# A change to a kernel

A Trainium2 kernel in Tile for eight cores. Each change is traced through the code before it is run; then its result is given, and at the end why.

## The inputs

From the reference program:

~~~python
D_MODEL = 1024
BATCH = 1
SEQ = 2048
DEPTH = 1
HEAD_DIM = 64
A_Q_HEADS = 8
A_KV_HEADS = 2
A_GROUP = A_Q_HEADS // A_KV_HEADS
B_HEADS = 4
B_V_DIM = 2 * HEAD_DIM
A_Q = A_Q_HEADS * HEAD_DIM
A_KV = A_KV_HEADS * HEAD_DIM
B_QK = B_HEADS * 2 * HEAD_DIM
B_V = B_HEADS * B_V_DIM
MIX_WIDTH = A_Q + B_V
IN_WIDTH = A_Q + 2 * A_KV + 2 * B_QK + B_V
D_FF = 4 * D_MODEL
GRID_W = 64
ROPE_THETA = 10000.0
REL_BUCKETS = 32
REL_MAX_DIST = 128
Q_BLOCK = 128
EPS = 1e-6
kernel_name = "hymba_style_gqa_diffattn_encoder_layer"
_drawn_inputs = setup_float32
def setup_float32(seed: int = 0) -> dict:
    key = jax.random.key(0)
    ks = jax.random.split(key, 20)
    f32 = jnp.float32
    nrm = lambda k, shape, s: jax.random.normal(k, shape, f32) * s
    return {
        "x": nrm(ks[0], (BATCH, SEQ, D_MODEL), 1.0),
        "attn_norm_g": 1.0 + nrm(ks[1], (DEPTH, D_MODEL), 0.05),
        "w_in": nrm(ks[2], (DEPTH, D_MODEL, IN_WIDTH), D_MODEL ** -0.5),
        "a_q_norm_g": 1.0 + nrm(ks[3], (DEPTH, HEAD_DIM), 0.05),
        "a_k_norm_g": 1.0 + nrm(ks[4], (DEPTH, HEAD_DIM), 0.05),
        "b_q_norm_g": 1.0 + nrm(ks[5], (DEPTH, HEAD_DIM), 0.05),
        "b_k_norm_g": 1.0 + nrm(ks[6], (DEPTH, HEAD_DIM), 0.05),
        "lambda_q1": nrm(ks[7], (DEPTH, HEAD_DIM), 0.1),
        "lambda_k1": nrm(ks[8], (DEPTH, HEAD_DIM), 0.1),
        "lambda_q2": nrm(ks[9], (DEPTH, HEAD_DIM), 0.1),
        "lambda_k2": nrm(ks[10], (DEPTH, HEAD_DIM), 0.1),
        "b_subln_g": 1.0 + nrm(ks[11], (DEPTH, B_V_DIM), 0.05),
        "rel_bias": nrm(ks[12], (REL_BUCKETS, B_HEADS), 0.5),
        "w_out": nrm(ks[13], (DEPTH, MIX_WIDTH, D_MODEL), MIX_WIDTH ** -0.5),
        "mlp_norm_g": 1.0 + nrm(ks[14], (DEPTH, D_MODEL), 0.05),
        "w_up": nrm(ks[15], (DEPTH, D_MODEL, D_FF), D_MODEL ** -0.5),
        "w_down": nrm(ks[16], (DEPTH, D_FF, D_MODEL), D_FF ** -0.5),
    }
def setup_float32(seed=0):
    import zlib
    import numpy as np
    out = dict(_drawn_inputs(seed))
    spreads = {}
    factors = {'a_q_norm_g': 8.0,
     'a_k_norm_g': 8.0,
     'lambda_k1': 23.44,
     'lambda_q2': 31.866,
     'lambda_k2': 53.156,
     'lambda_q1': 8.0}
    for name, (base, spread) in spreads.items():
        noise = np.random.default_rng([zlib.crc32(name.encode()), seed]).standard_normal(out[name].shape)
        drawn = base * np.exp(spread * noise) if base else spread * noise
        out[name] = __import__('jax').numpy.asarray(drawn.astype(out[name].dtype))
    for name, factor in factors.items():
        out[name] = (out[name] * factor).astype(out[name].dtype)
    return out
def setup_inputs():
    return {k: jnp.asarray(v).astype(jnp.bfloat16) for k, v in setup_float32(0).items()}
~~~

## The kernel

This version passes the check below. Parts that the changes do not touch are left out, as marked.

~~~python
import math
from contextlib import ExitStack
import numpy as np
import ml_dtypes
import concourse.bass as bass
from concourse import mybir
F32 = mybir.dt.float32
BF = mybir.dt.bfloat16
FH = mybir.dt.float16
ACT = mybir.ActivationFunctionType
ALU = mybir.AluOpType
AX = mybir.AxisListType
EPS = 1e-6
LAMBDA_INIT = 0.8 - 0.6 * math.exp(0.0)
GROUPS = [list(range(8))]
def input_shard_spec():
    return {"x": (None, ("core_a", "core_b", "hbm"), None)}
def _rope_tables():
    half = 32
    inv = (1.0 / (np.float32(10000.0) ** (np.arange(0, half, 2, dtype=np.float32) / np.float32(half)))).astype(np.float32)
    pos = np.arange(2048)
    ar = (pos // 64).astype(np.float32)[:, None] * inv[None, :]
    ac = (pos % 64).astype(np.float32)[:, None] * inv[None, :]
    cr, sr, cc, sc = np.cos(ar), np.sin(ar), np.cos(ac), np.sin(ac)
    c = np.concatenate([cr, cr, cc, cc], axis=1)
    s = np.concatenate([-sr, sr, -sc, sc], axis=1)
    return np.concatenate([c, s], axis=1).astype(np.float32)
def _bucket(rel):
    n = np.abs(rel)
    edges = np.array([12, 16, 23, 32, 46, 64, 91])
    large = 8 + (n[..., None] >= edges).sum(-1)
    return (rel > 0) * 16 + np.where(n < 8, n, np.minimum(large, 15))
# ... lines 33 to 45 left out
def _consts():
    c = np.zeros((128, 256), np.float32)
    c[:, 0:128] = np.eye(128)
    c[:, 128:256] = np.eye(128)[::-1]
    return c.astype(ml_dtypes.bfloat16)
def kernel(tc, ins, outs):
    nc = tc.nc
    out = outs[0]
    E_ = mybir.EngineType
    PE = E_.PE
# ... lines 56 to 64 left out
    w_d = nc.dram_tensor("bias_line", [4, 1024], BF)
    es = ExitStack()
    P0 = es.enter_context(tc.sbuf_pool(name="P0", bufs=1))
    Ws = ExitStack()
    W = Ws.enter_context(tc.sbuf_pool(name="W", bufs=1, side="right"))
    KVs = ExitStack()
    KV = KVs.enter_context(tc.sbuf_pool(name="KV", bufs=1))
    INs = ExitStack()
    IN = INs.enter_context(tc.sbuf_pool(name="IN", bufs=1, side="right"))
    TM = INs.enter_context(tc.sbuf_pool(name="TM", bufs=1, side="right"))
    PS = es.enter_context(tc.psum_pool(name="PS", bufs=3))
    def b2(name, dt=F32):
        return PS.tile([128, 2, 512] if dt == F32 else [128, 2, 1024], dt, name=name, tag="b2")
    def po(name, dt=F32):
        return PS.tile([128, 2, 512] if dt == F32 else [128, 2, 1024], dt, name=name, tag="o", bufs=1)
    warm = P0.tile([128, 1], F32, name="warm")
    nc.vector.memset(warm[:], 0.0)
    x_sb = P0.tile([128, 2, 1024], BF, name="x_sb")
    xv = ins["x"][0].rearrange("(t p) d -> p t d", p=128)
    w_in = ins["w_in"][0].rearrange("(c p) n -> p c n", p=128)
    cons = P0.tile([128, 256], BF, name="cons")
    gT = IN.tile([16, 128], BF, name="gT")
    w_kva = IN.tile([128, 8, 256], BF, name="w_kva")
    w_qa = IN.tile([128, 8, 512], BF, name="w_qa")
    w_kb = IN.tile([128, 8, 512], BF, name="w_kb")
    w_vb = IN.tile([128, 8, 512], BF, name="w_vb")
    w_qb = IN.tile([128, 8, 512], BF, name="w_qb")
    rope = IN.tile([128, 2, 128], F32, name="rope")
    oneh = IN.tile([32, 1032], BF, name="oneh")
    gb = KV.tile([128, 2, 64], BF, name="gb")
    g2 = KV.tile([128, 2], BF, name="g2")
    lamv = KV.tile([128, 4, 64], BF, name="lamv")
    subg = KV.tile([128, 128], BF, name="subg")
    rb = KV.tile([32, 4], BF, name="rb")
    rb0 = KV.tile([128, 4], BF, name="rb0")
    pro = ExitStack()
    pro.enter_context(tc.manual_schedule(engines={E_.SP, E_.Activation, E_.Pool, E_.DVE, E_.PE}))
    nc.sync.dma_start(out=x_sb[:, 0, :], in_=xv[:, 0, :])
    nc.scalar.dma_start(out=x_sb[:, 1, :], in_=xv[:, 1, :])
    nc.gpsimd.dma_start(out=cons[:], in_=cons_d[:, :])
    nc.scalar.activation(out=warm[:], in_=warm[:], func=ACT.Exp)
    nc.sync.dma_start(out=gT[0:8, :], in_=ins["attn_norm_g"][0].rearrange("(c p) -> c p", p=128))
    nc.sync.dma_start(out=gT[8:16, :], in_=ins["mlp_norm_g"][0].rearrange("(c p) -> c p", p=128))
    nc.sync.dma_start(out=w_kva[:], in_=w_in[:, :, 512:768])
    nc.gpsimd.dma_start(out=gb[:, 1, :], in_=ins["a_k_norm_g"][0].partition_broadcast(128))
    nc.gpsimd.dma_start(out=gb[:, 0, :], in_=ins["a_q_norm_g"][0].partition_broadcast(128))
    nc.gpsimd.dma_start(out=rb[:], in_=ins["rel_bias"][:, :])
    pid_s = nc.sync.partition_id()
# ... lines 113 to 120 left out
    ident = cons[:, 0:128]
    anti = cons[:, 128:256]
    identh = P0.tile([128, 128], FH, name="identh")
    nc.vector.tensor_copy(out=identh[:], in_=ident)
    onesc = P0.tile([128, 1], BF, name="onesc")
    nc.vector.memset(onesc[:], 1.0)
    recvA = KV.tile([128, 8, 516], FH, name="recvA")
    recvB = KV.tile([128, 8, 2056], BF, name="recvB")
    sendA = IN.tile([128, 516], FH, name="sendA")
    sendB = IN.tile([128, 2056], BF, name="sendB")
    vA_s = sendA[:, 256:516].bitcast(BF).rearrange("p (t k e) -> p t k e", t=2, k=2)
    vB_s = sendB[:, 1024:2056].rearrange("p (t h e) -> p t h e", t=2, h=4)
    nc.vector.memset(vA_s[:, :, :, 64:65], 1.0)
    nc.vector.memset(vB_s[:, :, :, 128:129], 1.0)
    qaug = KV.tile([128, 8, 256], FH, name="qaug")
    qpair = KV.tile([128, 4, 256], FH, name="qpair")
    qbT = KV.tile([128, 4, 256], BF, name="qbT")
    kaug = KV.tile([128, 2, 8, 256], FH, name="kaug")
    mpad = KV.tile([128, 2, 66], BF, name="mpad")
    mhalf = KV.tile([128, 16], F32, name="mhalf")
    nc.gpsimd.memset(mhalf[:], -0.5)
    nc.gpsimd.memset(mpad[:], 0.0)
    def rsqrt_pool(ms, n, pool, tag):
        a = pool.tile([128, n], F32, name="rsp_a", tag=tag + "a")
        nc.gpsimd.tensor_scalar(out=a[:], in0=ms, scalar1=EPS, scalar2=None, op0=ALU.add)
        nc.gpsimd.tensor_tensor(out=a[:], in0=a[:], in1=mhalf[:, 0:n], op=ALU.pow)
        return a
    def rsqrt_dve(ms, n, pool, tag, eps=EPS):
        a = pool.tile([128, n], F32, name="rsq_a", tag=tag + "a")
        nc.vector.tensor_scalar(out=a[:], in0=ms, scalar1=eps, scalar2=None, op0=ALU.add)
        h = pool.tile([128, n], F32, name="rsq_h", tag=tag + "h")
        nc.vector.tensor_scalar(out=h[:], in0=a[:], scalar1=-0.5, scalar2=None, op0=ALU.mult)
        y = pool.tile([128, n], F32, name="rsq_y", tag=tag + "y")
# ... lines 154 to 156 left out
        t = pool.tile([128, n], F32, name="rsq_t", tag=tag + "t")
        for _ in range(2):
# ... lines 159 to 162 left out
    gcol = P0.tile([128, 16], F32, name="gcol")
# ... lines 164 to 166 left out
    xT = IN.tile([128, 8, 256], FH, name="xT")
    ssx = TM.tile([128, 2], F32, name="x_ss")
    rx = []
    for tb in range(2):
        junk = TM.tile([128, 1024], BF, name="x_sq%d" % tb, tag="x_sq")
        nc.scalar.activation(
            out=junk[:], in_=x_sb[:, tb, :], func=ACT.Square, scale=1.0 / 32, accum_out=ssx[:, tb:tb + 1]
        )
        rx.append(rsqrt_pool(ssx[:, tb:tb + 1], 1, TM, "x%d" % tb))
    for tb in range(2):
        dg = TM.tile([128, 128], FH, name="dg%d" % tb)
        nc.vector.tensor_scalar(out=dg[:], in0=ident, scalar1=rx[tb][:], scalar2=None, op0=ALU.mult)
        ps = b2("ps_x%d" % tb)
        for c in range(8):
            nc.tensor.matmul(
                ps[:, c // 4, (c % 4) * 128:(c % 4 + 1) * 128], lhsT=x_sb[:, tb, c * 128:(c + 1) * 128], rhs=dg[:],
                start=True, stop=True,
            )
        for q in range(2):
            if tb == 1 and q == 1:
                for c in range(4, 8):
                    nc.scalar.activation(
                        out=xT[:, c, 128:256], in_=ps[:, 1, (c - 4) * 128:(c - 3) * 128], func=ACT.Copy,
                        scale=gcol[:, c:c + 1],
                    )
                continue
            nc.vector.tensor_tensor(
                out=xT[:, q * 4:q * 4 + 4, tb * 128:(tb + 1) * 128],
                in0=ps[:, q, :].rearrange("p (c t) -> p c t", c=4),
                in1=gcol[:, q * 4:q * 4 + 4].unsqueeze(2).to_broadcast([128, 4, 128]),
                op=ALU.mult,
            )
    ropeq = IN.tile([128, 2, 2, 64], FH, name="ropeq")
    ropek = IN.tile([128, 2, 2, 64], FH, name="ropek")
    def fold_rope(tab, gi, scl):
        g = gb[:, gi, :]
        gs = IN.tile([128, 2, 64], F32, name="gs%d" % gi)
        nc.vector.tensor_scalar(out=gs[:, 0, :], in0=g, scalar1=scl, scalar2=None, op0=ALU.mult)
        gv = g.rearrange("p (a b c) -> p a b c", a=2, b=2)
        gw = gs[:, 1, :].rearrange("p (a b c) -> p a b c", a=2, b=2)
        nc.vector.tensor_scalar(out=gw[:, :, 0, :], in0=gv[:, :, 1, :], scalar1=scl, scalar2=None, op0=ALU.mult)
        nc.vector.tensor_scalar(out=gw[:, :, 1, :], in0=gv[:, :, 0, :], scalar1=scl, scalar2=None, op0=ALU.mult)
        nc.vector.tensor_tensor(
            out=tab[:], in0=rope[:].rearrange("p t (a d) -> p t a d", a=2),
            in1=gs[:].unsqueeze(1).to_broadcast([128, 2, 2, 64]), op=ALU.mult
        )
    fold_rope(ropek, 1, 1.0)
    nc.vector.memset(kaug[64:128], 0.0)
    nc.vector.memset(qaug[64:128], 0.0)
    def proj(w, n, name):
        ps = b2(name)
        for tb in range(2):
            for c in range(8):
                nc.tensor.matmul(
                    ps[:, tb, 0:n], lhsT=xT[:, c, tb * 128:(tb + 1) * 128], rhs=w[:, c, 0:n], start=(c == 0), stop=(c == 7)
                )
        return ps
    def hn_sq(src, n, name):
        sq = TM.tile([128, 2, n, 64], F32, name=name + "_sq", tag="sq%d" % n)
        nc.scalar.activation(out=sq[:], in_=src, func=ACT.Square, scale=0.125)
        return sq
    def hn_r(sq, n, name, pool=False):
        ms = TM.tile([128, 2 * n], F32, name=name + "_ms", tag="ms%d" % n)
        nc.vector.tensor_reduce(
            out=ms[:], in_=sq[:].rearrange("p t h d -> p (t h) d"), axis=AX.X, op=ALU.add
        )
        if pool:
            return rsqrt_pool(ms[:], 2 * n, TM, "hp%d" % n)
        return rsqrt_dve(ms[:], 2 * n, TM, "hn%d" % n)
    def hn_xn(src, r, n, name, dt):
        xn = TM.tile([128, 2, n, 64], dt, name=name + "_xn", tag="xn%d%s" % (n, dt))
        rv = r[:].rearrange("p (t h) -> p t h", t=2)
        nc.vector.tensor_tensor(
            out=xn[:], in0=src, in1=rv.unsqueeze(3).to_broadcast([128, 2, n, 64]), op=ALU.mult
        )
        return xn
    def do_rope(xn, tab, n, name):
        t1 = TM.tile([128, 2, n, 64], FH, name=name + "_t1", tag="t1%d" % n)
        t2 = TM.tile([128, 2, n, 64], FH, name=name + "_t2", tag="t2%d" % n)
        if n == 8:
            ob = TM.tile([128, 4, 2, 2, 64], FH, name=name + "_ro", tag="ro%d" % n)
        else:
            ob = TM.tile([128, 2, n, 64], FH, name=name + "_ro", tag="ro%d" % n)
        for tb in range(2):
            nc.vector.tensor_tensor(
                out=t1[:, tb], in0=xn[:, tb], in1=tab[:, tb, 0, :].unsqueeze(1).to_broadcast([128, n, 64]), op=ALU.mult
            )
            xw = xn[:, tb].rearrange("p n (a b c) -> p n a b c", a=2, b=2)
            tv = t2[:, tb].rearrange("p n (a b c) -> p n a b c", a=2, b=2)
            sv = tab[:, tb, 1, :].rearrange("p (a b c) -> p a b c", a=2, b=2)
            for b in range(2):
                nc.vector.tensor_tensor(
                    out=tv[:, :, :, b, :],
                    in0=xw[:, :, :, 1 - b, :],
                    in1=sv[:, :, b, :].unsqueeze(1).to_broadcast([128, n, 2, 16]),
                    op=ALU.mult,
                )
        if n == 8:
            for tb in range(2):
                nc.vector.tensor_tensor(
                    out=ob[:].rearrange("p j t k d -> p t k j d")[:, tb],
                    in0=t1[:, tb].rearrange("p (k j) d -> p k j d", k=2),
                    in1=t2[:, tb].rearrange("p (k j) d -> p k j d", k=2), op=ALU.add
                )
        else:
            nc.vector.tensor_tensor(out=ob[:], in0=t1[:], in1=t2[:], op=ALU.add)
        return ob
    PA = KVs.enter_context(tc.sbuf_pool(name="PA", bufs=2))
    mps = {}
    def a_max(j, u):
        tb, ch = u // 4, u % 4
        if ch == 0:
            mps[j, tb] = PA.tile([128, 2, 4], F32, name="mp", tag="mp")
        mp = mps[j, tb]
        ps = b2("ps_mx")
        for kk in range(2):
            nc.tensor.matmul(
                ps[:, kk, :],
                lhsT=qpair[kk * 64:(kk + 1) * 64, j, tb * 128:(tb + 1) * 128],
                rhs=recvA[kk * 64:(kk + 1) * 64, ch * 2:ch * 2 + 2, 0:256],
                start=True,
                stop=True,
            )
        nc.vector.tensor_reduce(out=mp[:, :, ch], in_=ps[:], axis=AX.X, op=ALU.max)
        if ch == 3:
            nc.vector.tensor_reduce(out=mpad[:, tb, 64:66], in_=mp[:], axis=AX.X, op=ALU.max)
    def a_aug(j):
        ps = b2("ps_mt")
        for tb in range(2):
            nc.tensor.matmul(
                ps[0:66, 0, tb * 128:(tb + 1) * 128], lhsT=mpad[:, tb, :], rhs=ident, start=True, stop=True
            )
        nc.vector.tensor_scalar(
            out=qaug[64:66, :, :].rearrange("p (k j) q -> p k j q", k=2)[:, :, j, :],
            in0=ps[64:66, 0, 0:256].unsqueeze(1).to_broadcast([2, 2, 256]),
            scalar1=-1.0 / 64, scalar2=None, op0=ALU.mult,
        )
    def hv(ps, n):
        return ps[:, :, 0:n * 64].rearrange("p t (h d) -> p t h d", h=n)
    def transpose8(tp, bank, src, idt):
        for tb in range(2):
            xf = src[:, tb].rearrange("p n d -> p (n d)")
            for h in range(4):
                nc.tensor.transpose(
                    tp[:, bank, h * 256 + tb * 128:h * 256 + (tb + 1) * 128], xf[:, h * 128:(h + 1) * 128], idt
                )
    def bias_lines():
        wl = IN.tile([4, 1024], BF, name="wl")
        ps = b2("p_w")
        for i in range(2):
            nc.tensor.matmul(ps[0:4, i, :], lhsT=rb[:], rhs=oneh[:, i * 512:(i + 1) * 512], start=True, stop=True)
        nc.scalar.copy(out=wl[:], in_=ps[0:4].rearrange("p a b -> p (a b)"))
        nc.sync.dma_start(out=w_d[:, :], in_=wl[:])
        rbb = IN.tile([32, 4, 128], BF, name="rbb")
        nc.gpsimd.tensor_copy(out=rbb[:], in_=rb[:].unsqueeze(2).to_broadcast([32, 4, 128]))
        return rbb
    def hankel(start, n):
        v = w_d[:, bass.ds(start, n)]
        return bass.AP(v.tensor, v.offset, [[1, 128], [1024, 4], [1, n]])
    hk = IN.tile([128, 4, 640], BF, name="hk")
    cfar = KV.tile([128, 4, 8], F32, name="cfar")
    ebias = KV.tile([128, 4, 768], BF, name="ebias")
    ncf = KV.tile([128, 4, 3], F32, name="ncf")
    def near_bias(h):
        ps = b2("p_e%d" % h)
        nc.tensor.matmul(ps[:, 0, 0:256], lhsT=anti, rhs=hk[:, h, 384:640], start=True, stop=True)
        nc.tensor.matmul(ps[:, 1, 0:384], lhsT=anti, rhs=hk[:, h, 0:384], start=True, stop=True)
        nc.vector.tensor_scalar(
            out=ncf[:, h, 1:3], in0=ps[:, 0, 127:129], scalar1=-1.0, scalar2=None, op0=ALU.mult
        )
        nc.scalar.activation(out=ebias[:, h, 0:256], in_=ps[:, 1, 128:384], func=ACT.Exp, bias=ncf[:, h, 0:1])
        nc.scalar.activation(out=ebias[:, h, 256:512], in_=ps[:, 1, 0:256], func=ACT.Exp, bias=ncf[:, h, 0:1])
        nc.scalar.activation(out=ebias[:, h, 512:640], in_=ps[:, 0, 0:128], func=ACT.Exp, bias=ncf[:, h, 1:2])
        nc.scalar.activation(out=ebias[:, h, 640:768], in_=ps[:, 0, 128:256], func=ACT.Exp, bias=ncf[:, h, 2:3])
    with tc.collective(replica_groups=GROUPS, shared_outs=[recvA[:], recvB[:]], sems=2) as cc:
# ... lines 342 to 348 left out
        xn = hn_xn(hv(pka, 2), r, 2, "ka", FH)
        kr = do_rope(xn, ropek, 2, "ka")
        tp = po("tp_ka", FH)
        for tb in range(2):
# ... lines 353 to 370 left out
        pkb = proj(w_kb, 512, "p_kb")
        xn = hn_xn(hv(pqa, 8), r, 8, "qa", FH)
        sq = hn_sq(hv(pkb, 8), 8, "kb")
        rk = hn_r(sq, 8, "kb", True)
# ... lines 375 to 377 left out
        for j in range(4):
            for tb in range(2):
                nc.tensor.transpose(
                    tp[:, 0, j * 256 + tb * 128:j * 256 + (tb + 1) * 128],
                    qr[:, j, tb].rearrange("p k d -> p (k d)"), identh[:],
                )
        nc.scalar.copy(out=qpair[:].rearrange("p j t -> p (j t)"), in_=tp[:, 0, :])
        for tb in range(2):
            nc.scalar.copy(out=vB_s[:, tb, :, 0:128], in_=pvb[:, tb].rearrange("p (h e) -> p h e", h=4))
        nc.sync.dma_start(out=kaug[0:64, 1], in_=recvA[64:128, :, 0:256])
        xk = hn_xn(hv(pkb, 8), rk, 8, "kb", BF)
        a_max(0, 0)
        a_max(0, 1)
        tp = po("tp_kb", BF)
        transpose8(tp, 0, xk, ident)
        nc.scalar.copy(out=sendB[:, 0:1024], in_=tp[:, 0, :])
        cc.remote_dma_broadcast_einops(recvB[:], sendB[:], remote_sem=semB, repeat="R p f -> S p R f")
        cc.wait_inc(semB, 16, acquire=[recvB[:]])
    pqb = proj(w_qb, 512, "p_qb")
    sq = hn_sq(hv(pqb, 8), 8, "qb")
    tq = po("tp_qa", FH)
    for h in range(8):
        for tb in range(2):
            nc.tensor.transpose(
                tq[0:64, h // 4, (h % 4) * 256 + tb * 128:(h % 4) * 256 + (tb + 1) * 128],
                qr[:, h % 4, tb, h // 4, :], identh[:],
            )
    nc.scalar.copy(out=qaug[0:64, :, :].rearrange("p h t -> p (h t)"), in_=tq[0:64].rearrange("p a b -> p (a b)"))
    rq = hn_r(sq, 8, "qb", True)
    for u in range(2, 5):
        a_max(0, u)
    xq = hn_xn(hv(pqb, 8), rq, 8, "qb", BF)
    nc.vector.tensor_copy(out=kaug[0:64, 0], in_=recvA[0:64, :, 0:256])
    gqk = KV.tile([128, 1], F32, name="gqk")
    nc.gpsimd.tensor_tensor(out=gqk[:], in0=g2[:, 0:1], in1=g2[:, 1:2], op=ALU.mult)
    nc.gpsimd.tensor_scalar(out=gqk[:], in0=gqk[:], scalar1=0.125, scalar2=None, op0=ALU.mult)
    nc.gpsimd.tensor_scalar(
        out=ncf[:, :, 0], in0=rb0[:], scalar1=-1.0, scalar2=None, op0=ALU.mult
    )
    tp = po("tp_qb", BF)
# ... lines 418 to 421 left out
    for u in range(5, 8):
        a_max(0, u)
    a_aug(0)
    ps = po("p_cf")
    for h in range(4):
        nc.tensor.matmul(ps[:, 0, h * 8:h * 8 + 8], lhsT=rbb[:, h, :], rhs=oneh[:, 1024:1032], start=True, stop=True)
    nc.vector.tensor_copy(out=cfar[:].rearrange("p h r -> p (h r)"), in_=ps[:, 0, 0:32])
    for h in range(4):
        near_bias(h)
    lp = KV.tile([128, 2, 64], F32, name="lp")
    nc.gpsimd.tensor_tensor(out=lp[:], in0=lamv[:, 0:2, :], in1=lamv[:, 2:4, :], op=ALU.mult)
    ls = KV.tile([128, 2], F32, name="ls")
    nc.vector.tensor_reduce(out=ls[:], in_=lp[:], axis=AX.X, op=ALU.add)
    le = KV.tile([128, 2], F32, name="le")
    nc.scalar.activation(out=le[:], in_=ls[:], func=ACT.Exp)
    neglam = KV.tile([128, 1], F32, name="neglam")
    nc.gpsimd.tensor_tensor(out=neglam[:], in0=le[:, 1:2], in1=le[:, 0:1], op=ALU.subtract)
    nc.gpsimd.tensor_scalar(out=neglam[:], in0=neglam[:], scalar1=-LAMBDA_INIT, scalar2=None, op0=ALU.add)
    pro.close()
    INs.close()
    w_up_sb = {}
    w_up = ins["w_up"][0].rearrange("(c p) n -> p c n", p=128)
    def load_up(pool, i, gate=True):
        t = pool.tile([128, 8, 1024], BF, name="w_up_sb%d" % i)
        if gate:
            nc.gpsimd.tensor_copy(out=t[0:1, 0, 0:1], in_=recvB[0:1, 0, 0:1])
        nc.sync.dma_start(out=t[:], in_=w_up[:, :, i * 1024:(i + 1) * 1024])
        w_up_sb[i] = t
    w_out_sb = W.tile([128, 8, 1024], BF, name="w_out_sb")
    nc.gpsimd.tensor_copy(out=w_out_sb[0:1, 0, 0:1], in_=recvB[0:1, 0, 0:1])
    nc.sync.dma_start(out=w_out_sb[:], in_=ins["w_out"][0].rearrange("(c p) n -> p c n", p=128))
    Us = ExitStack()
    U = Us.enter_context(tc.sbuf_pool(name="U", bufs=1, side="right", reuse_waits="tile"))
    load_up(U, 0)
    load_up(U, 1)
    ATs = ExitStack()
    PB = ATs.enter_context(tc.sbuf_pool(name="PB", bufs=2, side="right", reuse_waits="tile"))
    AT = ATs.enter_context(tc.sbuf_pool(name="AT", bufs=1, side="right", reuse_waits="tile"))
    mixed = P0.tile([128, 2, 1024], BF, name="mixed")
    mixA = mixed[:, :, 0:512].rearrange("p t (k j e) -> p t k j e", k=2, j=4)
    pid_v = nc.vector.partition_id()
    s_mid = nc.vector.snap(pid_v)
    s_left = nc.vector.snap((pid_v + 7) % 8)
    s_right = nc.vector.snap((pid_v + 1) % 8)
    ptB = {}
    def b_scores(h, s):
        if s == 0:
            ptB[h] = PB.tile([128, 8, 2, 2, 256], BF, name="ptB", tag="ptB")
        pt = ptB[h]
        st = b2("stB")
        for kt in range(2):
            for c in range(2):
                nc.tensor.matmul(
                    st[:, c, kt * 256:(kt + 1) * 256],
                    lhsT=recvB[c * 64:(c + 1) * 64, s, h * 256 + kt * 128:h * 256 + kt * 128 + 128],
                    rhs=qbT[c * 64:(c + 1) * 64, h, :],
                    start=True,
                    stop=True,
                )
        nc.scalar.activation(
            out=pt[:, s, :, :, :].rearrange("p c k q -> p (c k q)"),
            in_=st[:].rearrange("p c q -> p (c q)"),
            func=ACT.Exp,
            bias=cfar[:, h, s:s + 1],
        )
    def b_fix(h):
        pt = ptB[h]
        def fix(sl, kt0, kt1, q0, q1, e0, e1):
            a = pt[:, bass.ds(sl, 1), :, kt0:kt1, q0:q1].rearrange("p s c k q -> p (s c) (k q)")
            e = ebias[:, h, e0:e1].unsqueeze(1).to_broadcast([128, 2, e1 - e0])
            nc.vector.tensor_tensor(out=a, in0=a, in1=e, op=ALU.mult)
        fix(s_mid, 0, 2, 0, 256, 0, 512)
        fix(s_left, 1, 2, 0, 128, 512, 640)
        fix(s_right, 0, 1, 128, 256, 640, 768)
    started = set()
    uid = [0]
    def acc(o, bank, ap, lhsT, rhs, last):
        key = (uid[0], bank)
        nc.tensor.matmul(
            ap, lhsT=lhsT, rhs=rhs, start=key not in started, stop=last, skip_group_check=True
        )
        started.add(key)
    def b_pv(h, s, o):
        pt = ptB[h]
        for kt in range(2):
            vofs = 1024 + kt * 516 + h * 129
            for i in range(4):
                bank, ofs = (0, i * 129) if i < 3 else (1, 0)
                acc(
                    o, bank, o[:, bank, ofs:ofs + 129], pt[:, s, i // 2, kt, (i % 2) * 128:(i % 2 + 1) * 128],
                    recvB[:, s, vofs:vofs + 129], s == 7 and kt == 1,
                )
    osBs = {}
    def b_evac(h, o):
        os_ = PA.tile([128, 4, 129], F32, name="osB", tag="osB", bufs=1)
        nc.vector.tensor_copy(out=os_[:, 0:3, :], in_=o[:, 0, 0:387].rearrange("p (i e) -> p i e", i=3))
        nc.vector.tensor_copy(out=os_[:, 3, :], in_=o[:, 1, 0:129])
        osBs[h] = os_
    def b_post(h):
        os_ = osBs[h]
        r = PA.tile([128, 4], F32, name="rB", tag="rB")
        nc.vector.reciprocal(out=r[:], in_=os_[:, :, 128])
        nc.vector.tensor_scalar(out=r[:, 2:4], in0=r[:, 2:4], scalar1=neglam[:], scalar2=None, op0=ALU.mult)
        ob = PA.tile([128, 2, 128], F32, name="obB", tag="obB", bufs=1)
        for qb in range(2):
            t = PA.tile([128, 128], F32, name="tB", tag="tB")
            nc.vector.tensor_scalar(out=t[:], in0=os_[:, qb, 0:128], scalar1=r[:, qb:qb + 1], scalar2=None, op0=ALU.mult)
            nc.vector.scalar_tensor_tensor(
                out=ob[:, qb, :], in0=os_[:, 2 + qb, 0:128], scalar=r[:, 2 + qb:3 + qb], in1=t[:], op0=ALU.mult, op1=ALU.add
            )
        yc = PA.tile([128, 2, 128], F32, name="ycB", tag="ycB", bufs=1)
        nc.vector.tensor_scalar(out=yc[:], in0=ob[:], scalar1=-(2.0 ** 72), scalar2=2.0 ** 72, op0=ALU.max, op1=ALU.min)
        sq = PA.tile([128, 2, 128], F32, name="sqB", tag="sqB", bufs=1)
        nc.vector.scalar_tensor_tensor(out=sq[:], in0=yc[:], scalar=2.0 ** -64, in1=yc[:], op0=ALU.mult, op1=ALU.mult)
        ss = PA.tile([128, 2], F32, name="ssB", tag="ssB")
        nc.vector.tensor_reduce(out=ss[:], in_=sq[:], axis=AX.X, op=ALU.add)
        fin = PA.tile([128, 2], F32, name="finB", tag="finB")
        nc.vector.tensor_scalar(
            out=fin[:], in0=ss[:], scalar1=2.0 ** 64, scalar2=1.0 - LAMBDA_INIT, op0=ALU.is_lt, op1=ALU.mult
        )
        ms = PA.tile([128, 2], F32, name="msB", tag="msB")
        nc.vector.tensor_scalar(out=ms[:], in0=ss[:], scalar1=2.0 ** 64, scalar2=2.0 ** 57, op0=ALU.min, op1=ALU.mult)
        nc.vector.tensor_scalar(out=ms[:], in0=ms[:], scalar1=EPS, scalar2=None, op0=ALU.add)
        rr = PA.tile([128, 2], F32, name="rrB", tag="rrB")
        nc.gpsimd.tensor_tensor(out=rr[:], in0=ms[:], in1=mhalf[:, 0:2], op=ALU.pow)
        nc.vector.tensor_tensor(out=rr[:], in0=rr[:], in1=fin[:], op=ALU.mult)
        for qb in range(2):
            nc.vector.scalar_tensor_tensor(
                out=mixed[:, qb, 512 + h * 128:512 + (h + 1) * 128], in0=ob[:, qb, :], scalar=rr[:, qb:qb + 1],
                in1=subg[:], op0=ALU.mult, op1=ALU.mult,
            )
    ptA = {}
    def a_scores(j, u):
        kv, sp = u // 4, u % 4
        h = kv * 4 + j
        st = b2("stA")
        for i in range(4):
            nc.tensor.matmul(
                st[:, i // 2, (i % 2) * 256:(i % 2 + 1) * 256],
                lhsT=kaug[:, kv, sp * 2 + i // 2, (i % 2) * 128:(i % 2 + 1) * 128],
                rhs=qaug[:, h, :],
                start=True,
                stop=True,
            )
        pt = PA.tile([128, 4, 256], BF, name="ptA", tag="ptA", bufs=3)
        nc.scalar.activation(
            out=pt[:].rearrange("p k q -> p (k q)"), in_=st[:].rearrange("p k q -> p (k q)"), func=ACT.Exp
        )
        ptA[j, u] = pt
    def a_pv(j, u, o):
        kv, sp = u // 4, u % 4
        pt = ptA[j, u]
        for i in range(4):
            vofs = 256 + (i % 2) * 130 + kv * 65
            for qb in range(2):
                ofs = 129 + (kv * 2 + qb) * 65
                acc(
                    o, 1, o[:, 1, ofs:ofs + 65], pt[:, i, qb * 128:(qb + 1) * 128],
                    recvA[:, sp * 2 + i // 2, vofs:vofs + 65].bitcast(BF), sp == 3 and i == 3,
                )
    def a_evac(j, o):
        ov = o[:, 1, 129:389].rearrange("p (k t e) -> p t k e", k=2, t=2)
        r = PA.tile([128, 2, 2], F32, name="rA", tag="rA")
        nc.vector.reciprocal(out=r[:], in_=ov[:, :, :, 64])
        nc.vector.tensor_tensor(
            out=mixA[:, :, :, j, :], in0=ov[:, :, :, 0:64], in1=r[:].unsqueeze(3).to_broadcast([128, 2, 2, 64]), op=ALU.mult
        )
    with tc.manual_schedule(engines={PE}):
        o = None
        for st_ in range(6):
            for u in range(8):
                if st_ + 1 < 4:
                    a_max(st_ + 1, u)
                if 1 <= st_ <= 4:
                    b_scores(st_ - 1, u)
                if st_ < 4:
                    a_scores(st_, u)
                sl, ul = (st_, u - 1) if u > 0 else (st_ - 1, 7)
                if ul == 0:
                    o = po("acc")
                    uid[0] += 1
                if sl >= 0:
                    if sl < 4:
                        a_pv(sl, ul, o)
                    if 0 <= sl - 2 < 4:
                        b_pv(sl - 2, ul, o)
                if u == 0 and st_ > 0:
                    if st_ - 1 < 4:
                        a_evac(st_ - 1, o)
                    if st_ >= 3:
                        b_evac(st_ - 3, o)
                        b_post(st_ - 3)
            if 1 <= st_ <= 4:
                b_fix(st_ - 1)
            if st_ + 1 < 4:
                a_aug(st_ + 1)
        b_pv(3, 7, o)
        b_evac(3, o)
        b_post(3)
    ATs.close()
    KVs.close()
    ML = es.enter_context(tc.sbuf_pool(name="ML", bufs=1, reuse_waits="tile"))
    MT = es.enter_context(tc.sbuf_pool(name="MT", bufs=2, reuse_waits="tile"))
    mixT = P0.tile([128, 8, 256], BF, name="mixT")
    hT = ML.tile([128, 8, 256], BF, name="hT")
    sqT = ML.tile([128, 8, 256], BF, name="sqT")
    x1b = ML.tile([128, 8, 256], BF, name="x1b")
    x1 = ML.tile([128, 2, 1024], F32, name="x1")
    xps = [b2("x1T%d" % i) for i in range(2)]
    def xacc(d, c):
        t = xps[d // 4]
        uid[0] = 100 + d // 4
        ap = t[:, (d % 4) // 2, (d % 2) * 256:(d % 2 + 1) * 256]
        if c < 0:
            for tb in range(2):
                acc(t, (d % 4) // 2, ap[:, tb * 128:(tb + 1) * 128], x_sb[:, tb, d * 128:(d + 1) * 128], ident, False)
        else:
            acc(t, (d % 4) // 2, ap, w_out_sb[:, c, d * 128:(d + 1) * 128], mixT[:, c, :], c == 7)
    def mix_t(c0, n):
        tp = b2("tp_mix", BF)
        for c in range(c0, c0 + n):
            for tb in range(2):
                nc.tensor.transpose(
                    tp[:, 0, (c - c0) * 256 + tb * 128:(c - c0) * 256 + (tb + 1) * 128],
                    mixed[:, tb, c * 128:(c + 1) * 128], ident,
                )
        nc.scalar.copy(out=mixT[:, c0:c0 + n, :].rearrange("p c t -> p (c t)"), in_=tp[:, 0, 0:n * 256])
    with tc.manual_schedule(engines={PE}):
        mix_t(0, 4)
        for d in range(8):
            xacc(d, -1)
        for c in range(4):
            for d in range(8):
                xacc(d, c)
        mix_t(4, 3)
        for c in range(4, 7):
            for d in range(8):
                xacc(d, c)
        mix_t(7, 1)
        for d in range(8):
            xacc(d, 7)
    for d in range(8):
        ap = xps[d // 4][:, (d % 4) // 2, (d % 2) * 256:(d % 2 + 1) * 256]
        if d % 2:
            nc.scalar.activation(out=hT[:, d, :], in_=ap, func=ACT.Copy, scale=gcol[:, 8 + d:9 + d])
        else:
            nc.vector.tensor_scalar(out=hT[:, d, :], in0=ap, scalar1=gcol[:, 8 + d:9 + d], scalar2=None, op0=ALU.mult)
    for i in range(2):
        v = xps[i][:].rearrange("p a b -> p (a b)")
# ... lines 671 to 677 left out
    for i in range(4):
        t = ML.tile([128, 8, 1024], BF, name="w_dn%d" % i)
# ... lines 680 to 683 left out
    uT = ML.tile([128, 32, 256], BF, name="uT")
    def up(f4):
        ps = b2("ps_u")
# ... lines 687 to 696 left out
        ur = MT.tile([128, 1024], BF, name="ur", tag="ur")
# ... lines 698 to 701 left out
    r2 = P0.tile([128, 2], F32, name="r2")
    with tc.manual_schedule(engines={PE}):
        up(0)
        up(1)
        ps = po("ps_ss")
        for tb in range(2):
# ... lines 708 to 714 left out
        for tb in range(2):
# ... lines 716 to 722 left out
    ysb = ML.tile([128, 2, 1024], BF, name="ysb")
    Us.close()
    YP = es.enter_context(tc.sbuf_pool(name="YP", bufs=1, side="right", reuse_waits="tile"))
    pieces = [(0, 0, 512), (0, 512, 512), (1, 0, 512), (1, 512, 256), (1, 768, 256)]
    yall = [YP.tile([128, 8, n], BF, name="yall%d" % i) for i, (_, _, n) in enumerate(pieces)]
    with tc.collective(replica_groups=GROUPS, shared_outs=[y[:] for y in yall], sems=len(pieces)) as cc:
        for i, (tb, d0, n) in enumerate(pieces):
# ... lines 730 to 749 left out
~~~

## The check

Each version is built for the chip and then run in the instruction-level simulator with its race detector on. The run must end, and the outputs must be finite and agree with the reference within bounds. A version can fail by a data race, a semaphore race, a deadlock, NaN or inf, wrong values, a read of memory that it has not written, or a refusal by the build. The simulator fills memory that was never written with NaN and refuses most reads of bytes that still belong to an earlier tile. Tile gives a tile its slot at its first write; tiles of one tag take their slots in the order in which the code first writes them, while other ready work may be reordered; a deadlock over slots is found when the kernel is built.

## Change 1, to the kernel above

~~~diff
--- before.py
+++ after.py
@@ -79,6 +79,16 @@
         return PS.tile([128, 2, 512] if dt == F32 else [128, 2, 1024], dt, name=name, tag="o", bufs=1)
     warm = P0.tile([128, 1], F32, name="warm")
     nc.vector.memset(warm[:], 0.0)
+    wz = P0.tile([128, 512], BF, name="wz")
+    nc.vector.memset(wz[:], 0.0)
+    wps = b2("ps_warm")
+    def warm_pe(n):
+        for _ in range(n):
+            nc.tensor.matmul(wps[:, 0, :], lhsT=wz[:, 0:128], rhs=wz[:], start=True, stop=True)
+    qaug = KV.tile([128, 8, 256], FH, name="qaug")
+    kaug = KV.tile([128, 2, 8, 256], FH, name="kaug")
+    nc.vector.memset(kaug[64:128], 0.0)
+    nc.vector.memset(qaug[64:128], 0.0)
     x_sb = P0.tile([128, 2, 1024], BF, name="x_sb")
     xv = ins["x"][0].rearrange("(t p) d -> p t d", p=128)
     w_in = ins["w_in"][0].rearrange("(c p) n -> p c n", p=128)
@@ -99,6 +109,7 @@
     rb0 = KV.tile([128, 4], BF, name="rb0")
     pro = ExitStack()
     pro.enter_context(tc.manual_schedule(engines={E_.SP, E_.Activation, E_.Pool, E_.DVE, E_.PE}))
+    warm_pe(14)
     nc.sync.dma_start(out=x_sb[:, 0, :], in_=xv[:, 0, :])
     nc.scalar.dma_start(out=x_sb[:, 1, :], in_=xv[:, 1, :])
     nc.gpsimd.dma_start(out=cons[:], in_=cons_d[:, :])
@@ -132,10 +143,8 @@
     vB_s = sendB[:, 1024:2056].rearrange("p (t h e) -> p t h e", t=2, h=4)
     nc.vector.memset(vA_s[:, :, :, 64:65], 1.0)
     nc.vector.memset(vB_s[:, :, :, 128:129], 1.0)
-    qaug = KV.tile([128, 8, 256], FH, name="qaug")
     qpair = KV.tile([128, 4, 256], FH, name="qpair")
     qbT = KV.tile([128, 4, 256], BF, name="qbT")
-    kaug = KV.tile([128, 2, 8, 256], FH, name="kaug")
     mpad = KV.tile([128, 2, 66], BF, name="mpad")
     mhalf = KV.tile([128, 16], F32, name="mhalf")
     nc.gpsimd.memset(mhalf[:], -0.5)
@@ -173,28 +182,29 @@
             out=junk[:], in_=x_sb[:, tb, :], func=ACT.Square, scale=1.0 / 32, accum_out=ssx[:, tb:tb + 1]
         )
         rx.append(rsqrt_pool(ssx[:, tb:tb + 1], 1, TM, "x%d" % tb))
+    dgs = []
     for tb in range(2):
         dg = TM.tile([128, 128], FH, name="dg%d" % tb)
         nc.vector.tensor_scalar(out=dg[:], in0=ident, scalar1=rx[tb][:], scalar2=None, op0=ALU.mult)
+        dgs.append(dg)
+    for tb in range(2):
         ps = b2("ps_x%d" % tb)
         for c in range(8):
             nc.tensor.matmul(
-                ps[:, c // 4, (c % 4) * 128:(c % 4 + 1) * 128], lhsT=x_sb[:, tb, c * 128:(c + 1) * 128], rhs=dg[:],
+                ps[:, c // 4, (c % 4) * 128:(c % 4 + 1) * 128], lhsT=x_sb[:, tb, c * 128:(c + 1) * 128], rhs=dgs[tb][:],
                 start=True, stop=True,
             )
-        for q in range(2):
-            if tb == 1 and q == 1:
-                for c in range(4, 8):
-                    nc.scalar.activation(
-                        out=xT[:, c, 128:256], in_=ps[:, 1, (c - 4) * 128:(c - 3) * 128], func=ACT.Copy,
-                        scale=gcol[:, c:c + 1],
-                    )
-                continue
-            nc.vector.tensor_tensor(
-                out=xT[:, q * 4:q * 4 + 4, tb * 128:(tb + 1) * 128],
-                in0=ps[:, q, :].rearrange("p (c t) -> p c t", c=4),
-                in1=gcol[:, q * 4:q * 4 + 4].unsqueeze(2).to_broadcast([128, 4, 128]),
-                op=ALU.mult,
+        warm_pe(2 + 3 * tb)
+        nc.vector.tensor_tensor(
+            out=xT[:, 0:4, tb * 128:(tb + 1) * 128],
+            in0=ps[:, 0, :].rearrange("p (c t) -> p c t", c=4),
+            in1=gcol[:, 0:4].unsqueeze(2).to_broadcast([128, 4, 128]),
+            op=ALU.mult,
+        )
+        for c in range(4, 8):
+            nc.scalar.activation(
+                out=xT[:, c, tb * 128:(tb + 1) * 128], in_=ps[:, 1, (c - 4) * 128:(c - 3) * 128], func=ACT.Copy,
+                scale=gcol[:, c:c + 1],
             )
     ropeq = IN.tile([128, 2, 2, 64], FH, name="ropeq")
     ropek = IN.tile([128, 2, 2, 64], FH, name="ropek")
@@ -211,8 +221,6 @@
             in1=gs[:].unsqueeze(1).to_broadcast([128, 2, 2, 64]), op=ALU.mult
         )
     fold_rope(ropek, 1, 1.0)
-    nc.vector.memset(kaug[64:128], 0.0)
-    nc.vector.memset(qaug[64:128], 0.0)
     def proj(w, n, name):
         ps = b2(name)
         for tb in range(2):
@@ -239,6 +247,14 @@
         nc.vector.tensor_tensor(
             out=xn[:], in0=src, in1=rv.unsqueeze(3).to_broadcast([128, 2, n, 64]), op=ALU.mult
         )
+        return xn
+    def hn_xn_act(src, r, n, name, dt):
+        xn = TM.tile([128, 2, n, 64], dt, name=name + "_xn", tag="xn%d%s" % (n, dt))
+        for tb in range(2):
+            for h in range(n):
+                nc.scalar.activation(
+                    out=xn[:, tb, h, :], in_=src[:, tb, h, :], func=ACT.Copy, scale=r[:, tb * n + h:tb * n + h + 1]
+                )
         return xn
     def do_rope(xn, tab, n, name):
         t1 = TM.tile([128, 2, n, 64], FH, name=name + "_t1", tag="t1%d" % n)
@@ -385,7 +401,7 @@
         for tb in range(2):
             nc.scalar.copy(out=vB_s[:, tb, :, 0:128], in_=pvb[:, tb].rearrange("p (h e) -> p h e", h=4))
         nc.sync.dma_start(out=kaug[0:64, 1], in_=recvA[64:128, :, 0:256])
-        xk = hn_xn(hv(pkb, 8), rk, 8, "kb", BF)
+        xk = hn_xn_act(hv(pkb, 8), rk, 8, "kb", BF)
         a_max(0, 0)
         a_max(0, 1)
         tp = po("tp_kb", BF)
@@ -393,6 +409,11 @@
         nc.scalar.copy(out=sendB[:, 0:1024], in_=tp[:, 0, :])
         cc.remote_dma_broadcast_einops(recvB[:], sendB[:], remote_sem=semB, repeat="R p f -> S p R f")
         cc.wait_inc(semB, 16, acquire=[recvB[:]])
+        gate_t = P0.tile([1, 1], BF, name="gate")
+        nc.gpsimd.tensor_copy(out=gate_t[:], in_=sendB[0:1, 0:1])
+    w_out_sb = W.tile([128, 8, 1024], BF, name="w_out_sb")
+    nc.gpsimd.tensor_copy(out=w_out_sb[0:1, 0, 0:1], in_=gate_t[:])
+    nc.sync.dma_start(out=w_out_sb[:], in_=ins["w_out"][0].rearrange("(c p) n -> p c n", p=128))
     pqb = proj(w_qb, 512, "p_qb")
     sq = hn_sq(hv(pqb, 8), 8, "qb")
     tq = po("tp_qa", FH)
@@ -406,7 +427,7 @@
     rq = hn_r(sq, 8, "qb", True)
     for u in range(2, 5):
         a_max(0, u)
-    xq = hn_xn(hv(pqb, 8), rq, 8, "qb", BF)
+    xq = hn_xn_act(hv(pqb, 8), rq, 8, "qb", BF)
     nc.vector.tensor_copy(out=kaug[0:64, 0], in_=recvA[0:64, :, 0:256])
     gqk = KV.tile([128, 1], F32, name="gqk")
     nc.gpsimd.tensor_tensor(out=gqk[:], in0=g2[:, 0:1], in1=g2[:, 1:2], op=ALU.mult)
@@ -426,6 +447,8 @@
     for h in range(4):
         nc.tensor.matmul(ps[:, 0, h * 8:h * 8 + 8], lhsT=rbb[:, h, :], rhs=oneh[:, 1024:1032], start=True, stop=True)
     nc.vector.tensor_copy(out=cfar[:].rearrange("p h r -> p (h r)"), in_=ps[:, 0, 0:32])
+    for u in range(2):
+        a_max(1, u)
     for h in range(4):
         near_bias(h)
     lp = KV.tile([128, 2, 64], F32, name="lp")
@@ -444,12 +467,9 @@
     def load_up(pool, i, gate=True):
         t = pool.tile([128, 8, 1024], BF, name="w_up_sb%d" % i)
         if gate:
-            nc.gpsimd.tensor_copy(out=t[0:1, 0, 0:1], in_=recvB[0:1, 0, 0:1])
+            nc.gpsimd.tensor_copy(out=t[0:1, 0, 0:1], in_=gate_t[:])
         nc.sync.dma_start(out=t[:], in_=w_up[:, :, i * 1024:(i + 1) * 1024])
         w_up_sb[i] = t
-    w_out_sb = W.tile([128, 8, 1024], BF, name="w_out_sb")
-    nc.gpsimd.tensor_copy(out=w_out_sb[0:1, 0, 0:1], in_=recvB[0:1, 0, 0:1])
-    nc.sync.dma_start(out=w_out_sb[:], in_=ins["w_out"][0].rearrange("(c p) n -> p c n", p=128))
     Us = ExitStack()
     U = Us.enter_context(tc.sbuf_pool(name="U", bufs=1, side="right", reuse_waits="tile"))
     load_up(U, 0)
@@ -459,10 +479,10 @@
     AT = ATs.enter_context(tc.sbuf_pool(name="AT", bufs=1, side="right", reuse_waits="tile"))
     mixed = P0.tile([128, 2, 1024], BF, name="mixed")
     mixA = mixed[:, :, 0:512].rearrange("p t (k j e) -> p t k j e", k=2, j=4)
-    pid_v = nc.vector.partition_id()
-    s_mid = nc.vector.snap(pid_v)
-    s_left = nc.vector.snap((pid_v + 7) % 8)
-    s_right = nc.vector.snap((pid_v + 1) % 8)
+    slots = {}
+    for e in (nc.vector, nc.gpsimd):
+        p_ = e.partition_id()
+        slots[e] = (e, e.snap(p_), e.snap((p_ + 7) % 8), e.snap((p_ + 1) % 8))
     ptB = {}
     def b_scores(h, s):
         if s == 0:
@@ -484,15 +504,15 @@
             func=ACT.Exp,
             bias=cfar[:, h, s:s + 1],
         )
-    def b_fix(h):
+    def b_fix(h, eng, sm, sl_, sr):
         pt = ptB[h]
         def fix(sl, kt0, kt1, q0, q1, e0, e1):
             a = pt[:, bass.ds(sl, 1), :, kt0:kt1, q0:q1].rearrange("p s c k q -> p (s c) (k q)")
             e = ebias[:, h, e0:e1].unsqueeze(1).to_broadcast([128, 2, e1 - e0])
-            nc.vector.tensor_tensor(out=a, in0=a, in1=e, op=ALU.mult)
-        fix(s_mid, 0, 2, 0, 256, 0, 512)
-        fix(s_left, 1, 2, 0, 128, 512, 640)
-        fix(s_right, 0, 1, 128, 256, 640, 768)
+            eng.tensor_tensor(out=a, in0=a, in1=e, op=ALU.mult)
+        fix(sm, 0, 2, 0, 256, 0, 512)
+        fix(sl_, 1, 2, 0, 128, 512, 640)
+        fix(sr, 0, 1, 128, 256, 640, 768)
     started = set()
     uid = [0]
     def acc(o, bank, ap, lhsT, rhs, last):
@@ -513,7 +533,7 @@
                 )
     osBs = {}
     def b_evac(h, o):
-        os_ = PA.tile([128, 4, 129], F32, name="osB", tag="osB", bufs=1)
+        os_ = PA.tile([128, 4, 129], F32, name="osB", tag="osB", bufs=2)
         nc.vector.tensor_copy(out=os_[:, 0:3, :], in_=o[:, 0, 0:387].rearrange("p (i e) -> p i e", i=3))
         nc.vector.tensor_copy(out=os_[:, 3, :], in_=o[:, 1, 0:129])
         osBs[h] = os_
@@ -521,35 +541,48 @@
         os_ = osBs[h]
         r = PA.tile([128, 4], F32, name="rB", tag="rB")
         nc.vector.reciprocal(out=r[:], in_=os_[:, :, 128])
+        yield
         nc.vector.tensor_scalar(out=r[:, 2:4], in0=r[:, 2:4], scalar1=neglam[:], scalar2=None, op0=ALU.mult)
+        yield
         ob = PA.tile([128, 2, 128], F32, name="obB", tag="obB", bufs=1)
         for qb in range(2):
             t = PA.tile([128, 128], F32, name="tB", tag="tB")
             nc.vector.tensor_scalar(out=t[:], in0=os_[:, qb, 0:128], scalar1=r[:, qb:qb + 1], scalar2=None, op0=ALU.mult)
+            yield
             nc.vector.scalar_tensor_tensor(
                 out=ob[:, qb, :], in0=os_[:, 2 + qb, 0:128], scalar=r[:, 2 + qb:3 + qb], in1=t[:], op0=ALU.mult, op1=ALU.add
             )
+            yield
         yc = PA.tile([128, 2, 128], F32, name="ycB", tag="ycB", bufs=1)
         nc.vector.tensor_scalar(out=yc[:], in0=ob[:], scalar1=-(2.0 ** 72), scalar2=2.0 ** 72, op0=ALU.max, op1=ALU.min)
+        yield
         sq = PA.tile([128, 2, 128], F32, name="sqB", tag="sqB", bufs=1)
         nc.vector.scalar_tensor_tensor(out=sq[:], in0=yc[:], scalar=2.0 ** -64, in1=yc[:], op0=ALU.mult, op1=ALU.mult)
+        yield
         ss = PA.tile([128, 2], F32, name="ssB", tag="ssB")
         nc.vector.tensor_reduce(out=ss[:], in_=sq[:], axis=AX.X, op=ALU.add)
+        yield
         fin = PA.tile([128, 2], F32, name="finB", tag="finB")
         nc.vector.tensor_scalar(
             out=fin[:], in0=ss[:], scalar1=2.0 ** 64, scalar2=1.0 - LAMBDA_INIT, op0=ALU.is_lt, op1=ALU.mult
         )
+        yield
         ms = PA.tile([128, 2], F32, name="msB", tag="msB")
         nc.vector.tensor_scalar(out=ms[:], in0=ss[:], scalar1=2.0 ** 64, scalar2=2.0 ** 57, op0=ALU.min, op1=ALU.mult)
+        yield
         nc.vector.tensor_scalar(out=ms[:], in0=ms[:], scalar1=EPS, scalar2=None, op0=ALU.add)
+        yield
         rr = PA.tile([128, 2], F32, name="rrB", tag="rrB")
         nc.gpsimd.tensor_tensor(out=rr[:], in0=ms[:], in1=mhalf[:, 0:2], op=ALU.pow)
+        yield
         nc.vector.tensor_tensor(out=rr[:], in0=rr[:], in1=fin[:], op=ALU.mult)
+        yield
         for qb in range(2):
             nc.vector.scalar_tensor_tensor(
                 out=mixed[:, qb, 512 + h * 128:512 + (h + 1) * 128], in0=ob[:, qb, :], scalar=rr[:, qb:qb + 1],
                 in1=subg[:], op0=ALU.mult, op1=ALU.mult,
             )
+            yield
     ptA = {}
     def a_scores(j, u):
         kv, sp = u // 4, u % 4
@@ -586,57 +619,20 @@
         nc.vector.tensor_tensor(
             out=mixA[:, :, :, j, :], in0=ov[:, :, :, 0:64], in1=r[:].unsqueeze(3).to_broadcast([128, 2, 2, 64]), op=ALU.mult
         )
-    with tc.manual_schedule(engines={PE}):
-        o = None
-        for st_ in range(6):
-            for u in range(8):
-                if st_ + 1 < 4:
-                    a_max(st_ + 1, u)
-                if 1 <= st_ <= 4:
-                    b_scores(st_ - 1, u)
-                if st_ < 4:
-                    a_scores(st_, u)
-                sl, ul = (st_, u - 1) if u > 0 else (st_ - 1, 7)
-                if ul == 0:
-                    o = po("acc")
-                    uid[0] += 1
-                if sl >= 0:
-                    if sl < 4:
-                        a_pv(sl, ul, o)
-                    if 0 <= sl - 2 < 4:
-                        b_pv(sl - 2, ul, o)
-                if u == 0 and st_ > 0:
-                    if st_ - 1 < 4:
-                        a_evac(st_ - 1, o)
-                    if st_ >= 3:
-                        b_evac(st_ - 3, o)
-                        b_post(st_ - 3)
-            if 1 <= st_ <= 4:
-                b_fix(st_ - 1)
-            if st_ + 1 < 4:
-                a_aug(st_ + 1)
-        b_pv(3, 7, o)
-        b_evac(3, o)
-        b_post(3)
-    ATs.close()
-    KVs.close()
-    ML = es.enter_context(tc.sbuf_pool(name="ML", bufs=1, reuse_waits="tile"))
-    MT = es.enter_context(tc.sbuf_pool(name="MT", bufs=2, reuse_waits="tile"))
     mixT = P0.tile([128, 8, 256], BF, name="mixT")
-    hT = ML.tile([128, 8, 256], BF, name="hT")
-    sqT = ML.tile([128, 8, 256], BF, name="sqT")
-    x1b = ML.tile([128, 8, 256], BF, name="x1b")
-    x1 = ML.tile([128, 2, 1024], F32, name="x1")
-    xps = [b2("x1T%d" % i) for i in range(2)]
-    def xacc(d, c):
+    xps = {}
+    def xacc(d, cs):
+        if d // 4 not in xps:
+            xps[d // 4] = b2("x1T%d" % (d // 4))
         t = xps[d // 4]
         uid[0] = 100 + d // 4
         ap = t[:, (d % 4) // 2, (d % 2) * 256:(d % 2 + 1) * 256]
-        if c < 0:
-            for tb in range(2):
-                acc(t, (d % 4) // 2, ap[:, tb * 128:(tb + 1) * 128], x_sb[:, tb, d * 128:(d + 1) * 128], ident, False)
-        else:
-            acc(t, (d % 4) // 2, ap, w_out_sb[:, c, d * 128:(d + 1) * 128], mixT[:, c, :], c == 7)
+        for c in cs:
+            if c < 0:
+                for tb in range(2):
+                    acc(t, (d % 4) // 2, ap[:, tb * 128:(tb + 1) * 128], x_sb[:, tb, d * 128:(d + 1) * 128], ident, False)
+            else:
+                acc(t, (d % 4) // 2, ap, w_out_sb[:, c, d * 128:(d + 1) * 128], mixT[:, c, :], c == 7)
     def mix_t(c0, n):
         tp = b2("tp_mix", BF)
         for c in range(c0, c0 + n):
@@ -647,19 +643,83 @@
                 )
         nc.scalar.copy(out=mixT[:, c0:c0 + n, :].rearrange("p c t -> p (c t)"), in_=tp[:, 0, 0:n * 256])
     with tc.manual_schedule(engines={PE}):
-        mix_t(0, 4)
+        o = None
+        post = None
+        for st_ in range(5):
+            for u in range(8):
+                jm, um = (st_ + 1, u + 2) if u < 6 else (st_ + 2, u - 6)
+                if jm < 4:
+                    a_max(jm, um)
+                if 1 <= st_ <= 4:
+                    b_scores(st_ - 1, u)
+                if st_ < 4:
+                    a_scores(st_, u)
+                if u == 1:
+                    o = po("acc")
+                    oid = st_ + 1
+                uid[0] = oid if o is not None else 0
+                sl, ul = (st_, u - 1) if u > 0 else (st_ - 1, 7)
+                if sl >= 0:
+                    if sl < 4:
+                        a_pv(sl, ul, o)
+                    if 0 <= sl - 2 < 4:
+                        for sb in {0: (), 1: (0, 1)}.get(ul, (ul,)):
+                            b_pv(sl - 2, sb, o)
+                if u == 0 and st_ > 0:
+                    if st_ - 1 < 4:
+                        a_evac(st_ - 1, o)
+                    if st_ >= 3:
+                        b_evac(st_ - 3, o)
+                        post = b_post(st_ - 3)
+                if u >= 2 and post is not None:
+                    for _ in range(4):
+                        next(post, None)
+                if u == 5 and st_ + 1 < 4:
+                    a_aug(st_ + 1)
+                if st_ == 4:
+                    if u == 1:
+                        mix_t(0, 4)
+                    if u >= 3 and u < 7:
+                        xacc(u - 3, range(-1, 4))
+            if post is not None:
+                for _ in post:
+                    pass
+                post = None
+            if 1 <= st_ <= 3:
+                b_fix(st_ - 1, *slots[nc.gpsimd])
+            if st_ == 4:
+                b_fix(3, *slots[nc.vector])
+        uid[0] = oid
+        b_pv(2, 7, o)
+        b_evac(2, o)
+        post2 = b_post(2)
+        for d in range(4, 8):
+            xacc(d, range(-1, 2))
+        o = po("acc")
+        uid[0] = 50
+        for s_ in range(8):
+            b_pv(3, s_, o)
+        b_evac(3, o)
+        for _ in b_post(3):
+            pass
+        for _ in post2:
+            pass
+        for d in range(4, 8):
+            xacc(d, range(2, 4))
+        mix_t(4, 3)
         for d in range(8):
-            xacc(d, -1)
-        for c in range(4):
-            for d in range(8):
-                xacc(d, c)
-        mix_t(4, 3)
-        for c in range(4, 7):
-            for d in range(8):
-                xacc(d, c)
+            xacc(d, range(4, 7))
         mix_t(7, 1)
         for d in range(8):
-            xacc(d, 7)
+            xacc(d, (7,))
+    ATs.close()
+    KVs.close()
+    ML = es.enter_context(tc.sbuf_pool(name="ML", bufs=1, reuse_waits="tile"))
+    MT = es.enter_context(tc.sbuf_pool(name="MT", bufs=2, reuse_waits="tile"))
+    hT = ML.tile([128, 8, 256], BF, name="hT")
+    sqT = ML.tile([128, 8, 256], BF, name="sqT")
+    x1b = ML.tile([128, 8, 256], BF, name="x1b")
+    x1 = ML.tile([128, 2, 1024], F32, name="x1")
     for d in range(8):
         ap = xps[d // 4][:, (d % 4) // 2, (d % 2) * 256:(d % 2 + 1) * 256]
         if d % 2:
~~~

### Trace

1. The diff, hunk by hunk.
 - `wz` (P0, 1024 B) and `wps` (tag "b2") appear. `qaug` and `kaug` and their zero memsets move up.
 - `warm_pe(14)` opens the manual region. `warm_pe(2 + 3 * tb)` follows each x transpose.
 - Both `dg` tiles are built first. `xT` chunks 4..7 go to ScalarE for both tb.
 - `hn_xn_act` does `xk` and `xq` on ScalarE.
 - `gate_t` (P0) gates `w_out_sb` and `w_up`. The `w_out_sb` load moves up.
 - `a_max(1, 0..1)` moves into the prologue.
 - `b_fix` takes an engine. `osB` gets 2 slots. `b_post` becomes a generator.
 - The main loop has 5 stages. `a_max` runs two units ahead, and `mix_t`/`xacc` merge into the attention. The ML and MT pools open later.

2. PSUM capacity: "b2" has 3 slots of 2 banks and "o" has 1, which fills all 8 banks. `wps` lives from the first `warm_pe` to `warm_pe(5)`, so `ps_x0` and `ps_x1` take the other two slots. The lines making `gcol` are left out; if they use a b2 tile, it is freed before `ps_x1` needs a slot. Would a strict ring instead give `ps_x1` the slot of `wps`, whose last use comes later? Slots come from a free pool: the old ending held both `x1T` tiles while two `tp_mix` tiles passed through the third slot, which a ring could not have served. If `proj` waits for `wps`, the final matmul of `wps` precedes it on PE. No cycle.

3. Is `wz` written before it is read? `nc.vector.memset(wz[:], 0.0)` covers all 128x512. Output is 512 fp32, one bank, and nobody reads it. Legal.

4. Moved memsets: do zeros land on something set later? They only move earlier, so a setter that came after them still does. The setter of `kaug` rows 64:66 is not printed. Rows 0:64 are written by the printed copies and the DMA.

5. `xT`: DVE writes chunks 0..3 from bank 0, and ScalarE writes 4..7 from `ps[:, 1, (c-4)*128:...]`, for columns tb*128. All 8x256 are written. The two readers use different banks, so no collision arises.

6. `hn_xn_act`: `r` is [128, 16] in (t h) order, and `tb * n + h` runs 0..15. With tb=1, h=7 it takes column 15. ScalarE reads PSUM and writes bf16 to SBUF, with a [128,1] scale: legal. ScalarE's order is `vB_s` copies, `xk`, `sendB` copy, `qaug` copy, `xq`. `rk` and `rq` come from Pool without needing any later ScalarE work.

7. Does the Pool gate stall a cycle? `gate_t` reads `sendB[0:1, 0:1]`, written by the ScalarE copy of `tp_kb`, which needs `xk` and `rk`. `rk` is earlier on Pool; `rq` is later and is needed only by `xq`. No loop.

8. The old gate read `recvB`, so it also waited for semB; the new one does not. Can `w_up` overwrite `sendB` while the remote DMA still reads it? U sits on the right where IN was, and its tiles must wait for the release of IN's tiles, whose accessors include `cc.remote_dma_broadcast_einops(recvB[:], sendB[:], ...)`. The old semB wait counted arrivals at this core, so it never proved that this core's sends to others had finished. That protection must come from the tracked read. `w_out_sb` lies in W, opened before IN, with its own space. This remains a residual doubt, because the collective's internals are not printed.

9. Space in the prologue, roughly: P0 14 KiB, KV 64.5, PA 14.5, W 16, IN 58.5, TM 20, together near 187 KiB. The usable size is about 208 KiB by the Trainium skill's SBUF page. Growth is about 3 KiB. Fits.

10. `a_max` by hand. The prologue does j=1 units 0, 1. Stage 0 does j=1 units 2..7 at u=0..5, then j=2 units 0, 1. `a_aug(1)` at u=5 follows `a_max(1, 7)` in that iteration. Stage 2 finishes j=3. Each j is complete before `a_aug(j)`, and `mpad` is next written by `a_max(j+1, 3)` afterward. Tag "mp" with 2 slots: [1,0] takes the slot of [0,0], already reduced. Closed.

11. `b_fix` on Pool: operands `pt` and `ebias` are SBUF bf16 and PSUM is not touched, so the GpSimd rule holds. Registers are snapped on `nc.gpsimd` itself. `b_fix(0)` is traced after stage 1's last `b_scores`; `b_pv(0, 0)` first runs at stage 2, u=2, through `1: (0, 1)`. The middle units follow singly, and unit 7 comes at u=0 of stage 3. All eight are covered. `b_fix(3)` on VectorE precedes `b_pv(3, ...)`.

12. `ptB` has 2 slots: `ptB[2]` is first written at stage 3, u=0, needing `b_pv(0, 7)`, which PE issues after the stB and stA matmuls. Those need two b2 slots, and `a_pv(2, 7)` needs an earlier exp. PE reaches `b_pv(0, 7)`. No deadlock.

13. Accumulation flags. `acc` sets start for the first matmul in each (uid, bank). Stage 2: `a_pv(2, 0)` starts bank 1; later columns of B find clear bits and overwrite. Does `xacc` corrupt uid? It sets 100, but `uid[0] = oid` is restored on each u, and before `b_pv(2, 7, o)`. At u=0 `oid` is still the previous stage's value, matching `o`. The final B head uses uid 50, unused elsewhere. Good.

14. `xacc` sums: d 0..3 take -1..3 at u=3..6; d 4..7 take -1..1, then 2..3; all take 4..6, then 7. Each chunk appears once. `mix_t(0, 4)` at stage 4, u=1 follows `a_evac(3)` at u=0. `mix_t(4, 3)` follows the draining of `post2`; `mix_t(7, 1)` follows `b_post(3)`. `x1T0` and `x1T1` leave one b2 slot for `tp_mix`, enough.

15. Generators: `b_post` has about 16 yields, and u=2..7 gives 24 steps, then a drain. At the end `b_post(3)` runs wholly before `post2`, so "obB" with one slot has no interleaved owners. `osB[2]` and `osB[3]` fill the two slots; `osB[1]` was drained.

16. "o" tile: the new `acc` at u=1 follows `a_evac` and `b_evac` at u=0; the last follows `b_evac(2)`. After closing ATs and KVs, `xps` is PSUM, `mixT` and `w_out_sb` are in P0 and W, so the later readers stay valid.

17. Weighing: no fault was reached. The riskiest new access is the `w_up` DMA into the space of `sendB` without the semB wait; the release of the tracked `sendB` read closes it. The forecast is that the version passes.

Verdict before the run: it passes the check (chance of passing: 80 in 100).

### Result

The version passed the check.

## Why change 1 passed

A near version deadlocked:

~~~text
concourse.bass_interp.DeadlockException: Deadlock detected!
Tile osB_1846 (needed by I-1847, InstTensorCopy from kernel.py::537) is waiting for a slot of tag 'osB' (without tag= or offset=, a tile's tag is its name) of pool 'PA' (bufs=1); all of that tag's slots are held by osB_1761.
If the tiles on a line above must be live at the same time, raise bufs= for their tag or give some of them another tag.
Core 0, ins I-1848, InstTensorCopy from kernel.py::538 deadlocked waiting for instruction I-1847, InstTensorCopy from kernel.py::537 to start in instruction I-1848
[cut]
~~~

From that version to this one:

~~~diff
--- before.py
+++ after.py
@@ -534,5 +534,5 @@
     osBs = {}
     def b_evac(h, o):
-        os_ = PA.tile([128, 4, 129], F32, name="osB", tag="osB", bufs=1)
+        os_ = PA.tile([128, 4, 129], F32, name="osB", tag="osB", bufs=2)
         nc.vector.tensor_copy(out=os_[:, 0:3, :], in_=o[:, 0, 0:387].rearrange("p (i e) -> p i e", i=3))
         nc.vector.tensor_copy(out=os_[:, 3, :], in_=o[:, 1, 0:129])
~~~

The tightest place is the end of the attention. `b_evac(2, o)` writes one `osB` tile, and `post2 = b_post(2)` only creates a generator. `b_evac(3, o)` then first-writes the next `osB` tile, `b_post(3)` is drained, and only after that is `post2`. Two `osB` tiles must therefore live at once, and `bufs=2` allows it.

The near version had `bufs=1`. Its message says `osB_1846`, needed by I-1847, waits while `osB_1761` holds the only slot; these are the tiles of heads 3 and 2, because every earlier head's `b_post` is finished in the code before the next `osB` tile is first written. The rule, stated under "The check", is that tiles of one tag are first written in code order. Head 2's readers of `osB` in `post2` write tiles of "rB", "tB" and "obB", each behind head 3's tiles of the same tag. Head 3's tiles of these tags need head 3's `osB`, and that needs head 2's release. The cycle closes, and DVE reordering cannot break it.

In the earlier kernel `b_post` ran right after each `b_evac`, so one slot sufficed there. In the loop, the `next(post, None)` calls at u=2..7 run heads 0 and 1 to their end before the next `b_evac`, so `for _ in post` finds nothing left. Nothing about the chip is shown by this simulator pass.

The trace in hindsight. Step 15 decided it: "`osB[2]` and `osB[3]` fill the two slots; `osB[1]` was drained". Its counts hold: 16 yields against 6 × 4 = 24 steps. It did not say that one slot would deadlock.

Step 6 is incomplete in "ScalarE's order is `vB_s` copies, `xk`, `sendB` copy, `qaug` copy, `xq`": the listed order is right, but the Square of `hn_sq(hv(pqb, 8), 8, "qb")` stands between the `sendB` and `qaug` copies. It precedes `xq`, so the conclusion holds.

Step 17 named the `w_up` load over `sendB` as riskiest; the run closes that doubt in the simulator, while the near version's failure was over `osB`. Steps 2, 4 and 8 rested partly on unprinted lines.

To carry over. When a helper becomes a generator whose draining is deferred past the next tile's first write, count how many tiles of each tag it reads must live together, and compare that with `bufs`.
